# A change to a kernel

A Trainium2 kernel in Tile. Each change is traced through the code before it is run; then its result is given, and at the end why.

## The inputs

From the reference program:

~~~python
D_MODEL = 2048
BATCH = 1
SEQ = 256
DEPTH = 1
CHUNK = 64
N_META = 16
EPS = 1e-5
ALPHA = (2 * DEPTH) ** 0.25
BETA = (8 * DEPTH) ** -0.25
MIX_WIDTH = D_MODEL
MIX_A = MIX_WIDTH // 2
MIX_B = MIX_WIDTH - MIX_A
A_HEAD_DIM = 128
A_HEADS = MIX_A // A_HEAD_DIM
A_KV_RANK = 256
IDX_HEADS = 16
IDX_DIM = 64
TOPK_MAX = 256
Q_BLOCK = 128
REL_BUCKETS = 32
REL_MAX_DIST = 128
G_HEADS = 4
G_VAL_DIM = MIX_B // G_HEADS
G_KEY_DIM = G_VAL_DIM // 2
G_GATE_RANK = 16
G_GATE_NORM = 16.0
P_HEADS = 8
P_NKEYS = 128
P_NEXPERTS = P_NKEYS * P_NKEYS
P_QDIM = 256
P_TOPK = 16
P_BLOCK = 256
SPLITS = (A_HEADS * A_HEAD_DIM,
          A_KV_RANK,
          IDX_HEADS * IDX_DIM,
          IDX_DIM,
          IDX_HEADS,
          G_HEADS * G_KEY_DIM,
          G_HEADS * G_KEY_DIM,
          G_HEADS * G_VAL_DIM,
          G_GATE_RANK,
          G_HEADS * G_VAL_DIM)
IN_COLS = sum(SPLITS)
kernel_name = 'hybrid_dsa_gla_peer_stream_encoder'
_drawn_inputs = setup_inputs
def setup_inputs(seed: int = 0) -> dict:
    key = jax.random.key(seed)
    ks = jax.random.split(key, 20)
    f32 = jnp.float32
    def nrm(k, shape, scale):
        return jax.random.normal(k, shape, f32) * scale
    return {
        'x': nrm(ks[0], (BATCH, SEQ, D_MODEL), 1.0),
        'meta_tokens': nrm(ks[1], (N_META, D_MODEL), 1.0),
        'ln0_g': 1.0 + nrm(ks[2], (D_MODEL,), 0.02),
        'ln0_b': nrm(ks[3], (D_MODEL,), 0.02),
        'rel_bias': nrm(ks[4], (REL_BUCKETS, A_HEADS), 0.5),
        'w_in': nrm(ks[5], (DEPTH, D_MODEL, IN_COLS), D_MODEL ** -0.5),
        'w_uk': nrm(ks[6], (DEPTH, A_HEADS, A_KV_RANK, A_HEAD_DIM), A_HEAD_DIM ** -0.5),
        'w_uv': nrm(ks[7], (DEPTH, A_HEADS, A_KV_RANK, A_HEAD_DIM), A_KV_RANK ** -0.5),
        'w_gk2': nrm(ks[8], (DEPTH, G_GATE_RANK, G_HEADS * G_KEY_DIM), G_GATE_RANK ** -0.5),
        'b_gk': nrm(ks[9], (DEPTH, G_HEADS * G_KEY_DIM), 0.1),
        'gla_norm_g': 1.0 + nrm(ks[10], (DEPTH, G_VAL_DIM), 0.02),
        'w_out': nrm(ks[11], (DEPTH, MIX_WIDTH, D_MODEL), BETA * MIX_WIDTH ** -0.5),
        'ln1_g': 1.0 + nrm(ks[12], (DEPTH, D_MODEL), 0.02),
        'ln1_b': nrm(ks[13], (DEPTH, D_MODEL), 0.02),
        'w_pq': nrm(ks[14], (DEPTH, D_MODEL, P_HEADS * P_QDIM), D_MODEL ** -0.5),
        'sub_keys': nrm(ks[15], (DEPTH, P_HEADS, 2, P_NKEYS, P_QDIM // 2), (P_QDIM // 2) ** -0.5),
        'u_tab': nrm(ks[16], (DEPTH, P_NEXPERTS, D_MODEL), D_MODEL ** -0.5),
        'v_tab': nrm(ks[17], (DEPTH, P_NEXPERTS, D_MODEL), BETA * P_HEADS ** -0.5),
        'ln2_g': 1.0 + nrm(ks[18], (DEPTH, D_MODEL), 0.02),
        'ln2_b': nrm(ks[19], (DEPTH, D_MODEL), 0.02),
    }
def setup_inputs(seed=0):
    import zlib
    import numpy as np
    out = dict(_drawn_inputs(seed))
    spreads = {}
    factors = {'b_gk': 4.405, 'gla_norm_g': 19.332, 'ln2_g': 22.971, 'ln2_b': 23.523, 'rel_bias': 4.792}
    for name, (base, spread) in spreads.items():
        noise = np.random.default_rng([zlib.crc32(name.encode()), seed]).standard_normal(out[name].shape)
        drawn = base * np.exp(spread * noise) if base else spread * noise
        out[name] = __import__('jax').numpy.asarray(drawn.astype(out[name].dtype))
    for name, factor in factors.items():
        out[name] = (out[name] * factor).astype(out[name].dtype)
    return out
~~~

## The kernel

This version passes the check below. Parts that the changes do not touch are left out, as marked.

~~~python
from collections import deque
from contextlib import ExitStack
import numpy as np
import concourse.bass as bass
import concourse.tile as tile
from concourse import mybir
from concourse._compat import with_exitstack
F32 = mybir.dt.float32
F32R = mybir.dt.float32r
F16 = mybir.dt.float16
BF16 = mybir.dt.bfloat16
U8 = mybir.dt.uint8
U32 = mybir.dt.uint32
AF = mybir.ActivationFunctionType
ALU = mybir.AluOpType
AX = mybir.AxisListType
P = 128
D = 2048
KT = 16
NM = 16
S = 256
L = NM + S
EPS = 1e-5
ALPHA = 2.0 ** 0.25
NEG = -3.0e38
TOPK = 64
# ... lines 27 to 39 stand in the diff
    sm = ctx.enter_context(tc.tile_pool(name="sm", bufs=2))
    psp = ctx.enter_context(tc.tile_pool(name="psp", bufs=8, space=bass.MemoryType.PSUM))
    dram = ctx.enter_context(tc.tile_pool(name="dram", bufs=1, space=bass.MemoryType.DRAM))
    def psum():
        return psp.tile([P, 512], F32, name="ps")
    def tmp():
# ... lines 46 to 60 stand in the diff
            wait[0] = gap
            try:
                next(u)
                active.append(u)
            except StopIteration:
                pass
    def drain():
        while queue or active:
            step()
    pool_part = [0]
    def load(src):
        raw = st.tile([P, D], F32, name="raw", bufs=2)
# ... lines 73 to 76 left out
    def split(raw, pin=False):
        order = tc.keep_in_program_order if pin else lambda ins: ins
        wh = st.tile([P, D], F32R, name="wh", bufs=2)
        wl = st.tile([P, D], F32R, name="wl", bufs=2)
        cut = D - pool_part[0]
        H = D // 2
        nc.scalar.copy(out=wh[:, :H], in_=raw[:, :H])
        order(nc.vector.tensor_tensor(out=wl[:, :H], in0=raw[:, :H], in1=wh[:, :H].bitcast(F32), op=ALU.subtract))
        def rest():
            nc.scalar.copy(out=wh[:, H:], in_=raw[:, H:])
            if cut > H:
                order(nc.vector.tensor_tensor(out=wl[:, H:cut], in0=raw[:, H:cut], in1=wh[:, H:cut].bitcast(F32), op=ALU.subtract))
            if cut < D:
                nc.gpsimd.tensor_tensor(out=wl[:, cut:], in0=raw[:, cut:], in1=wh[:, cut:].bitcast(F32), op=ALU.subtract)
        rests.append(rest)
# ... lines 92 to 99 left out
    def run(tiles, after=()):
        srcs = [t[0] for t in tiles] + list(after)
        for i, (src, use) in enumerate(tiles):
            w = ahead.pop() if ahead else load_split(src)
            while rests:
                rests.pop()()
            if i + 1 < len(srcs):
                ahead.append(load_split(srcs[i + 1]))
            use(*w)
# ... lines 109 to 112 left out
    def project(wh, wl, hT, lo, hi):
        ps = psum()[:, :hi - lo]
        for kt in range(KT):
            ks = slice(kt * P, (kt + 1) * P)
            mm3(ps, wh[:, ks], wl[:, ks], hT[:, kt, 0, lo:hi], hT[:, kt, 1, lo:hi], kt == 0, kt == KT - 1)
# ... lines 118 to 120 left out
    def project_wide(wh, wl, hT):
        ps = psum()
        for kt in range(KT):
            wk, rk = wh[:, kt * P:(kt + 1) * P], wl[:, kt * P:(kt + 1) * P]
            if kt:
                nc.tensor.matmul(ps[:, :S], rk, hT[:, kt, 0, :S], start=False, stop=False)
            nc.tensor.matmul(ps.rearrange("p (x t) -> p x t", x=2), wk, hT[:, kt, :, :S], start=kt == 0, stop=kt == KT - 1)
            if kt == 0:
                nc.tensor.matmul(ps[:, :S], rk, hT[:, kt, 0, :S], start=False, stop=False)
            if kt % 4 == 3 and kt < KT - 1:
                tick(kt // 4)
        low, out = tmp(), tmp()
        nc.scalar.copy(out=low[:, :S], in_=ps[:, S:])
        nc.vector.tensor_tensor(out=out[:, :S], in0=ps[:, :S], in1=low[:, :S], op=ALU.add)
        return out[:, :S]
    ident = const.tile([P, P], F32, name="ident")
    lnp = const.tile([P, 4, KT], F32, name="lnp")
    nc.sync.dma_start(out=ident, in_=a["c_ident"])
# ... lines 139 to 142 left out
    def rsqrt_steps(out, v, scale):
        n, m = out.shape
        w = sm.tile([P, 3, 8], F32, name="rsq")
        vv, r, t = w[:n, 0, :m], w[:n, 1, :m], w[:n, 2, :m]
        nc.vector.tensor_scalar(out=vv, in0=v, scalar1=scale, scalar2=EPS, op0=ALU.mult, op1=ALU.add)
        nc.vector.tensor_scalar(out=t.bitcast(U32), in0=vv.bitcast(U32), scalar1=1, scalar2=None, op0=ALU.logical_shift_right)
        nc.vector.tensor_scalar(out=r.bitcast(U32), in0=t.bitcast(U32), scalar1=-1.0, scalar2=float(0x5F3759DF), op0=ALU.mult, op1=ALU.add)
        for it in range(3):
            if m == 1:
                nc.vector.scalar_tensor_tensor(out=t, in0=r, scalar=vv, in1=r, op0=ALU.mult, op1=ALU.mult)
            else:
                nc.vector.tensor_tensor(out=t, in0=vv, in1=r, op=ALU.mult)
                nc.vector.tensor_tensor(out=t, in0=t, in1=r, op=ALU.mult)
            nc.vector.tensor_scalar(out=t, in0=t, scalar1=-0.5, scalar2=1.5, op0=ALU.mult, op1=ALU.add)
# ... lines 157 to 174 left out
    mem = g.tile([P, 24576], F32, name="mem")
# ... lines 176 to 191 left out
    iqT, ckvT, aqT, yB = take(8, S), take(2, L), take(8, S), take(8, S)
    yA = aqT
    o = aqT.rearrange("p (t h) v -> p t h v", t=2)
    gkT, vG, gqT, b, kd = take(GW), take(3, 1024), take(4, S), take(GW), take(3, 512)
    AT = [take(4, P) for t in range(2)]
    rst = take(GW // 2).bitcast(BF16)
    wu2 = mem[:, off[0] - 9376:off[0] - 9376 + 2 * D]
    wu = [mem[:, off[0] - 9376 + D * i:off[0] - 9376 + D * (i + 1)] for i in range(2)]
# ... lines 200 to 207 left out
    xm, junk = arena[:NM, 4096:6144], mem[:NM, 12800:14848]
    xs = [arena[:, t * D:(t + 1) * D] for t in range(2)]
    xT = mem[:, 8000:8000 + KT * L].rearrange("p (k t) -> p k t", k=KT)
# ... lines 211 to 213 left out
    mvs = const.tile([P, 2, 3], F32, name="mvs")
    nc.gpsimd.memset(mvs, 1.0)
    part = sm.tile([P, 4], F32, name="part")
    nc.scalar.activation(out=junk, in_=xm, func=AF.Identity, accum_out=part[:NM, 0:1])
    nc.scalar.mul(out=part[:NM, 1:2], in_=part[:NM, 0:1], mul=-1.0 / D)
    nc.scalar.mul(out=mvs[:NM, 0, 2:3], in_=part[:NM, 0:1], mul=1.0 / D)
    nc.scalar.activation(out=junk, in_=xm, func=AF.Square, bias=part[:NM, 1:2], accum_out=part[:NM, 2:3])
    nc.scalar.mul(out=mvs[:NM, 1, 2:3], in_=part[:NM, 2:3], mul=1.0 / D)
    for t in range(2):
        stt = sm.tile([P, 4, 6], F32, name="bnst")
# ... lines 224 to 229 left out
    pss = [psum(), psum()]
    def spread(x):
        for i, (lo, n) in enumerate(((NM, P), (NM + P, P), (0, NM))):
            col = arena[:, 6144 + P * (2 * i + x):6144 + P * (2 * i + x + 1)]
            nc.scalar.copy(out=col[:n], in_=mvs[:n, x, i:i + 1].broadcast_to([n, P]))
            nc.tensor.matmul(pss[x][:, lo:lo + n], col[:n], ident[:n, :n], start=True, stop=True)
    spread(0)
    mean = tmp()
# ... lines 238 to 240 left out
    ahead.append(split(w0, True))
    hT = g.tile([P, KT, 2, L], F32R, name="actT")
    for kt in range(KT):
        if kt == 6:
            rests.pop()()
        xk, full = xT[:, kt], tmp()
        (nc.vector if kt % 4 == 0 else nc.gpsimd).tensor_tensor(out=xk, in0=xk, in1=mean, op=ALU.subtract)
        nc.vector.tensor_tensor(out=xk, in0=xk, in1=pss[1][:, :L], op=ALU.mult)
        nc.scalar.activation(out=full, in_=xk, func=AF.Identity, scale=lnp[:, 0, kt:kt + 1], bias=lnp[:, 1, kt:kt + 1])
# ... lines 250 to 253 left out
        nc.vector.tensor_tensor(out=hT[:, kt, 1], in0=full, in1=hT[:, kt, 0].bitcast(F32), op=ALU.subtract)
# ... lines 255 to 259 left out
    negI = const.tile([P, P], BF16, name="negI")
    flip = const.tile([P, P], F32, name="flip")
    wgk = const.tile([80, 512], F32, name="wgk")
    glp = const.tile([P, 6], F32, name="glp")
    lev = const.tile([P, 7, P], U8, name="lev")
    levf = mem[:, 11264:12160]
    nc.gpsimd.dma_start(out=wgk[64:80], in_=a["w_gk2"])
    nc.gpsimd.dma_start(out=glp, in_=a["gla_p"])
    bvd = dram.tile([8, 400], F32, name="bvd")
    def parameters():
        rb = yB[:32, 0, :8]
        nc.gpsimd.dma_start(out=rb, in_=a["rel_bias"])
        oneh = yB.rearrange("p h s -> p (h s)")[:32, 256:656]
        nc.gpsimd.dma_start(out=oneh, in_=a["c_bucket"])
        nc.gpsimd.dma_start(out=flip, in_=a["c_flip"])
        nc.gpsimd.dma_start(out=levf, in_=a["c_lev"])
        yield
        yield
        yield
        nc.scalar.mul(out=negI, in_=ident, mul=-1.0e30)
        ps = psum()
        nc.tensor.matmul(ps[:8, :400], rb, oneh, start=True, stop=True)
        yield
        bv = yB.rearrange("p h s -> p (h s)")[:8, 768:1168]
# ... lines 284 to 289 stand in the diff
        nc.vector.tensor_copy(out=ikT[:64], in_=ps[:64])
        nc.gpsimd.dma_start(out=ikT[64:], in_=ikT[:64])
        step()
    def index_weights():
        ps = psum()
        for t in range(2):
            nc.tensor.transpose(out=ps[:, t * 16:(t + 1) * 16], in_=misc[96:112, NM + t * P:NM + (t + 1) * P], identity=ident[96:112, 96:112])
        yield
        nc.vector.tensor_copy(out=iw, in_=ps[:, :32].rearrange("p (t i) -> p t i", t=2))
    def use_gk(h):
        def f(wh, wl):
            ps = project(wh, wl, hT, 0, L)
            m, x = gview(gkT)
            nc.scalar.copy(out=m[:, h], in_=ps[:, :NM])
            nc.scalar.copy(out=x[:, h], in_=ps[:, NM:])
            step()
        return f
    def use_gv(j):
        def f(wh, wl):
            ps = project(wh, wl, hT, 0, L)
            gvT = tmp()
            nc.scalar.copy(out=gvT, in_=ps)
            active.append(turn(j, gvT))
            step()
        return f
    def turn(j, gvT):
        yield
        ps = psum()
        for i, (k0, k1) in enumerate(KTILES):
            nc.tensor.transpose(out=ps[:k1 - k0, i * P:(i + 1) * P], in_=gvT[:, k0:k1], identity=ident)
# ... lines 320 to 322 left out
    def use_copy(dst, lo, scale=1.0):
        def f(wh, wl):
            nc.scalar.mul(out=dst, in_=project(wh, wl, hT, lo, L), mul=scale)
            step()
        return f
    def use_aq(h):
        def f(wh, wl):
            nc.scalar.mul(out=aqT[:, h], in_=project(wh, wl, hT, NM, L), mul=128.0 ** -0.5)
            for t in range(2):
                add(attend(h, t), 2)
            step()
        return f
    def use_go(j):
        def f(wh, wl):
            ps = project(wh, wl, hT, NM, L)
            sl = tmp()
            nc.scalar.activation(out=sl[:, :S], in_=ps, func=AF.Silu)
            nc.vector.tensor_tensor(out=yB[:, j], in0=yB[:, j], in1=sl[:, :S], op=ALU.mult)
            step()
        return f
    el = const.tile([P, 16], F32, name="el")
    def gates():
# ... lines 345 to 347 left out
        for h in range(4):
            ps = psum()
            nc.tensor.matmul(ps[:, :L], wgk[64:80, h * P:(h + 1) * P], misc[64:80], start=True, stop=True)
            pss.append(ps)
        yield
        for h, ps in enumerate(pss):
# ... lines 354 to 358 left out
        nc.scalar.activation(out=e1, in_=e1, func=AF.Exp, scale=-1.0)
        yield
        nc.scalar.activation(out=e1, in_=e1, func=AF.Ln, bias=1.0)
        yield
        yield
        nc.vector.scalar_tensor_tensor(out=zb, in0=zb, scalar=0.0, in1=e1, op0=ALU.min, op1=ALU.subtract)
        nc.vector.tensor_tensor_scan(out=b, data0=rst, data1=zb, initial=0.0, op0=ALU.mult, op1=ALU.add)
        yield
        e2 = ws[2]
        for lo, n, w in ((0, 4, NM), (XM, 16, 64)):
            v = cview(b[:, lo:lo + n * w], w)
            nc.vector.tensor_tensor(out=cview(e2[:, lo:lo + n * w], w), in0=v, in1=v[:, :, w - 1:w].broadcast_to([P, n, w]), op=ALU.subtract)
        yield
        nc.scalar.activation(out=e2, in_=e2, func=AF.Exp, scale=-1.0 / 16)
        nc.scalar.activation(out=el, in_=cview(bx, 64)[:, :, 63:64].rearrange("p c m -> p (c m)"), func=AF.Exp, scale=1.0 / 16)
    def decayed_keys():
        e2 = ws[2]
        nc.vector.tensor_tensor(out=e2, in0=e2, in1=gkT, op=ALU.mult)
# ... lines 377 to 379 left out
        for i in range(3):
            ps = psum()
            n = NM if i == 0 else P
            for h in range(4):
                src = e2m[:, h] if i == 0 else e2x[:, h, (i - 1) * P:i * P]
                nc.tensor.transpose(out=ps[:n, h * P:(h + 1) * P], in_=src, identity=ident)
            pss.append(ps[:n])
        yield
        for i, ps in enumerate(pss):
# ... lines 389 to 413 left out
        for t, ps in enumerate(pss):
# ... lines 415 to 423 left out
    def chunk(c):
# ... lines 425 to 435 left out
        for h, ps in enumerate(pss):
# ... lines 437 to 441 left out
        rows = slice(64 * (c % 2), 64 * (c % 2) + 64)
# ... lines 443 to 474 left out
        for hf, ps in enumerate(pss):
# ... lines 476 to 490 left out
        for h, ps in zip(hs, pss):
            nc.scalar.copy(out=band[:, h], in_=ps[:, :L])
    def keys(hs):
        pss = []
        for h in hs:
# ... lines 496 to 498 left out
            pss.append(ps)
        yield
        for h, ps in zip(hs, pss):
            nc.scalar.copy(out=kT[:, h], in_=ps[:, :L])
    def values(i):
        k0, k1 = KTILES[i]
        pss = []
        for c in range(2):
            ps = psum()
            for r in range(2):
                nc.tensor.matmul(ps[:k1 - k0], ckvT[:, r, k0:k1], wu[1][:, r * 1024 + c * 512:r * 1024 + (c + 1) * 512], start=r == 0, stop=r == 1)
            pss.append(ps)
        yield
        for c, ps in enumerate(pss):
            nc.scalar.copy(out=vA[:k1 - k0, i, c * 512:(c + 1) * 512], in_=ps[:k1 - k0])
    score = [sm.tile([P, L], F32, name="acc") for _ in range(2)]
    work = [sm.tile([P, L], F32, name="work") for _ in range(2)]
    nsel = [sm.tile([P, L], BF16, name="nsel") for _ in range(2)]
    def index_heads(t, hds):
# ... lines 518 to 520 left out
        for hd in hds:
            hs = slice(64 * (hd % 2), 64 * (hd % 2) + 64)
            ps = psum()
            nc.tensor.matmul(ps[:, :nk], iqT[hs, hd // 2, t * P:(t + 1) * P], ikT[hs, :nk], start=True, stop=True)
            pss.append(ps)
        yield
        rls = []
        for ps in pss:
            rl = tmp()
            nc.scalar.activation(out=rl[:, :nk], in_=ps[:, :nk], func=AF.Relu, scale=1.0 / 32.0)
            rls.append(rl)
        yield
        for hd, rl in zip(hds, rls):
            if hd == 0:
                nc.vector.tensor_scalar(out=acc[:, :nk], in0=rl[:, :nk], scalar1=iw[:, t, 0:1], scalar2=None, op0=ALU.mult)
            else:
                nc.vector.scalar_tensor_tensor(out=acc[:, :nk], in0=rl[:, :nk], scalar=iw[:, t, hd:hd + 1], in1=acc[:, :nk], op0=ALU.mult, op1=ALU.add)
    def choose(t):
# ... lines 539 to 541 left out
        for i in range(TOPK // 8):
            m8 = sm.tile([P, 8], F32, name="m8")
# ... lines 544 to 548 left out
        nc.vector.tensor_tensor(out=nsel[t][:, :nk], in0=wk[:, :nk], in1=acc[:, :nk], op=ALU.is_equal)
    def attend(h, t):
        nk = KTILES[t + 1][1]
        qs = slice(t * P, (t + 1) * P)
        ps = psum()
# ... lines 554 to 556 left out
        lg = tmp()
        mx = sm.tile([P, 4], F32, name="mx", bufs=4)
        nc.vector.tensor_tensor_reduce(out=lg[:, :nk], in0=ps[:, :nk], in1=band[:, h, L - nk:], scale=1.0, scalar=NEG,
                                       op0=ALU.add, op1=ALU.max, accum_out=mx[:, 0:1])
        nc.vector.tensor_scalar(out=mx[:, 1:2], in0=mx[:, 0:1], scalar1=-1.0, scalar2=None, op0=ALU.mult)
        yield
        nc.scalar.activation(out=lg[:, :nk], in_=lg[:, :nk], func=AF.Exp, bias=mx[:, 1:2], accum_out=mx[:, 2:3])
        yield
        nc.vector.reciprocal(out=mx[:, 3:4], in_=mx[:, 2:3])
        nc.vector.tensor_scalar(out=lg[:, :nk], in0=lg[:, :nk], scalar1=mx[:, 3:4], scalar2=None, op0=ALU.mult)
        yield
        pst = psum()
        for i in range(t + 2):
            k0, k1 = KTILES[i]
            nc.tensor.transpose(out=pst[:k1 - k0, i * P:(i + 1) * P], in_=lg[:, k0:k1], identity=ident)
        yield
        pT = sm.tile([P, 3, P], F32, name="pT")
# ... lines 574 to 576 left out
        ps = psum()
# ... lines 578 to 581 left out
        nc.vector.tensor_copy(out=yA[:, h, qs], in_=ps[:, :P])
    xr = wu2.rearrange("p (t d) -> p t d", t=2)
    def affine(dst, i, row):
        nc.gpsimd.dma_start(out=row, in_=a["ln_rows"][i:i + 1, :].broadcast_to([P, D]))
        for t in range(2):
            nc.gpsimd.tensor_tensor(out=dst[:, t], in0=dst[:, t], in1=row, op=ALU.mult if i % 2 == 0 else ALU.add)
    def residual():
        nc.gpsimd.dma_start(out=xr, in_=a["x"].rearrange("(t p) d -> p t d", p=P))
        for t in range(2):
            nc.vector.tensor_scalar(out=xr[:, t], in0=xr[:, t], scalar1=mvs[:, 0, t:t + 1], scalar2=mvs[:, 1, t:t + 1], op0=ALU.subtract, op1=ALU.mult)
        affine(xr, 0, mem[:, 18784:20832])
        affine(xr, 1, mem[:, 20832:22880])
# ... lines 594 to 599 stand in the diff
    add(decayed_keys(), 3)
    run([(w_in[5 + h], use_copy(gqT[:, h], NM, 128.0 ** -0.5)) for h in range(4)], [w_in[9]])
    for li, s_ in ((6, 0), (0, 32), (1, 16), (2, 8), (3, 4), (4, 2), (5, 1)):
        add(level(li, s_), 4)
    run([(w_in[9 + j], use_gv(j)) for j in range(8)], [w_in[17]])
    add(queries_decayed(), alone=True)
    for c in range(4):
        add(chunk(c), alone=True)
    add(out_norm(), alone=True)
    for h in range(4):
        add(out_transposed(h), alone=h == 0)
    add(load_bands(), alone=True)
    run([(w_in[17 + j], use_copy(iqT[:, j], NM)) for j in range(8)], [w_in[25]])
    run([(w_in[25 + j], use_copy(ckvT[:, j], 0)) for j in range(2)], [w_in[27]])
    for t in range(2):
# ... lines 615 to 617 left out
        add(choose(t), alone=True)
    for i in range(3):
        add(values(i))
    run([(w_in[27 + j], use_go(j)) for j in range(8)], [w_in[35]])
    drain()
    residual()
    run([(w_in[35 + j], use_aq(j)) for j in range(8)], [w_out[2]])
    yT = g.tile([P, KT, 2, L], F32R, name="actT")
    def split_y(src, k0):
        for i in range(4):
            ks, js = slice(k0 + 2 * i, k0 + 2 * i + 2), slice(2 * i, 2 * i + 2)
            nc.scalar.copy(out=yT[:, ks, 0, :S], in_=src[:, js])
            nc.vector.tensor_tensor(out=yT[:, ks, 1, :S], in0=src[:, js], in1=yT[:, ks, 0, :S].bitcast(F32), op=ALU.subtract)
    pm = {}
    st1 = [sm.tile([P, 4, 6], F32, name="bnst") for _ in range(2)]
    QS = (2, 3, 0, 1)
    def use_out(c, q):
        first, last = q == QS[0], q == QS[3]
        def f(wh, wl):
            if first:
                pm[c] = [psum(), psum()]
                if c == 0:
                    split_y(yB, 8)
            if q == QS[2] and c == 0:
                drain()
                split_y(yA, 0)
            for t, k in [(t, k) for t in range(2) for k in range(4)]:
                ts_, ks = slice(t * P, (t + 1) * P), slice(k * 512, (k + 1) * 512)
                kt = 4 * q + k
                nc.tensor.matmul(pm[c][t], yT[:, kt, 0, ts_], wh[:, ks], start=first and k == 0, stop=False)
                nc.tensor.matmul(pm[c][t], yT[:, kt, 0, ts_], wl[:, ks], start=False, stop=False)
                nc.tensor.matmul(pm[c][t], yT[:, kt, 1, ts_], wh[:, ks], start=False, stop=last and k == 3)
                if k % 2:
                    tick(2 * t + k // 2)
                if last and k == 3:
                    cs = slice(c * 512, (c + 1) * 512)
                    nc.vector.scalar_tensor_tensor(out=xr[:, t, cs], in0=xr[:, t, cs], scalar=ALPHA, in1=pm[c][t], op0=ALU.mult, op1=ALU.add)
                    stats(st1[t], xr[:, t], P, c)
                    if c == 3:
                        normalize(st1[t], xr[:, t], P)
        return f
    w_pq = a["w_pq"]
    run([(w_out[4 * c + q], use_out(c, q)) for c in range(4) for q in QS], [w_pq[0]])
    hT = g.tile([P, KT, 2, L], F32R, name="actT")
    for kt in range(KT):
        ps = psum()
        for t in range(2):
            nc.tensor.transpose(out=ps[:, t * P:(t + 1) * P], in_=xr[:, t, kt * P:(kt + 1) * P], identity=ident)
# ... lines 666 to 694 stand in the diff
        nc.vector.match_replace(out=wk[:, :n], in_to_replace=v[:, :8], in_values=src, imm_value=-3.2e38)
        nc.vector.max(out=v[:, 8:], in_=wk[:, :n])
        nc.vector.max_index(out=i[:, :8], in_max=v[:, :8], in_values=src)
        nc.vector.max_index(out=i[:, 8:], in_max=v[:, 8:], in_values=wk[:, :n])
    qh = {}
    def use_pq(j):
        def f(wh, wl):
            qh[j] = tmp()
            nc.scalar.copy(out=qh[j][:, :S], in_=project(wh, wl, hT, 0, S))
            if j % 2:
                for t in range(2):
                    active.append(scores(j // 2, t))
            step()
        return f
    def scores(h, t):
        yield
        ps = psum()
# ... lines 712 to 720 stand in the diff
        for c in range(2):
            top16(v16[:, c], ix[:, t, c, hs], sc[:, c * P:(c + 1) * P], P)
            yield
        cand = sm.tile([P, 256], F32, name="cand", tag="work")
        nc.vector.tensor_tensor(out=cand.rearrange("p (a b) -> p a b", a=16), in0=v16[:, 0].unsqueeze(2).broadcast_to([P, 16, 16]),
# ... lines 726 to 799 stand in the diff
            step()
        return f
    def block(j):
        return max(k for k in range(len(BLOCKS)) if STARTS[k] <= j)
    pv = []
    st2 = [sm.tile([P, 4, 6], F32, name="bnst") for _ in range(2)]
    wv = {}
    def weigh(j):
        gt = gts[(j // 2) % 2]
        nc.sync.dma_start(out=gt, in_=gd[j:j + 2].rearrange("j p t -> p j t"))
        bk = block(j)
        buf, i = act[bk % 2], j - STARTS[bk]
        nc.vector.tensor_tensor(out=gt, in0=gt, in1=buf[:, i:i + 2], op=ALU.mult)
        for k in range(2):
            wh_ = g.tile([P, S], F32R, name="vwh", bufs=2)
            wl_ = g.tile([P, S], F32R, name="vwl", bufs=2)
            nc.scalar.copy(out=wh_, in_=gt[:, k])
            nc.vector.tensor_tensor(out=wl_, in0=gt[:, k], in1=wh_.bitcast(F32), op=ALU.subtract)
            wv[j + k] = wh_, wl_
    def use_v(j):
        bk = block(j)
        i, last = j - STARTS[bk], j == STARTS[bk] + BLOCKS[bk] - 1
        def half(t, tiles):
            ts_ = slice(t * P, (t + 1) * P)
            for c in range(4):
                cs = slice(c * 512, (c + 1) * 512)
                if c % 2:
                    tick(2 * t + c // 2)
                for jj, (vh, vl) in tiles:
                    wh_, wl_ = wv[jj]
                    mm3(pv[t * 4 + c], wh_[:, ts_], wl_[:, ts_], vh[:, cs], vl[:, cs], jj == STARTS[bk], jj == j and last)
                if last:
                    dst = acc[:, t, cs]
                    if bk == 0:
                        nc.vector.scalar_tensor_tensor(out=dst, in0=dst, scalar=ALPHA, in1=pv[t * 4 + c], op0=ALU.mult, op1=ALU.add)
# ... lines 835 to 838 left out
        def f(*v):
            if j % 2 == 0:
                weigh(j)
            if i == 0:
                pv[:] = [psum() for _ in range(8)]
            half(0, [(j, v)])
            if j == P - 2:
                kept.append((j, v))
            elif j == P - 1:
                ln2_finish(0)
                half(1, kept + [(j, v)])
                ln2_finish(1)
            else:
                half(1, [(j, v)])
        return f
    kept = []
    row2 = [mem[:, D * i:D * (i + 1)] for i in range(2)]
    def ln2_finish(t):
        mv = sm.tile([P, 2], F32, name="bnmv")
        nc.vector.bn_aggr(out=mv, in_=st2[t])
        rsqrt_eps(mv[:, 1:2], mv[:, 1:2], 1.0)
        nb_ = sm.tile([P, 1], F32, name="nb")
        nc.vector.scalar_tensor_tensor(out=nb_, in0=mv[:, 0:1], scalar=-1.0, in1=mv[:, 1:2], op0=ALU.mult, op1=ALU.mult)
        for q in (3, 0, 1, 2):
            cs = slice(q * 512, (q + 1) * 512)
            dst, gr, br = acc[:, t, cs], row2[0][:, cs], row2[1][:, cs]
            if q == 3:
                nc.scalar.activation(out=dst, in_=dst, func=AF.Identity, scale=mv[:, 1:2], bias=nb_)
                nc.gpsimd.tensor_tensor(out=dst, in0=dst, in1=gr, op=ALU.mult)
                nc.gpsimd.tensor_tensor(out=dst, in0=dst, in1=br, op=ALU.add)
            else:
                nc.vector.scalar_tensor_tensor(out=dst, in0=dst, scalar=mv[:, 0:1], in1=gr, op0=ALU.subtract, op1=ALU.mult)
# ... lines 871 to 891 stand in the diff
            for t in range(2):
                for c in range(4):
# ... lines 894 to 912 stand in the diff
        if last:
            for i in range(2):
# ... lines 915 to 923 stand in the diff
    j, i = np.arange(P)[:, None], np.arange(P)[None, :]
    m = []
    for s in (32, 16, 8, 4, 2, 1):
        m.append((j // (2 * s) == i // (2 * s)) & (j % (2 * s) < s) & (i % (2 * s) >= s))
    m.append(j == i)
    return np.ascontiguousarray(np.stack(m, 1).astype(np.float32).reshape(P, 7 * P))
def bucket_onehot():
    rel = np.arange(400) - 271
    n = np.abs(rel)
    nf = np.maximum(n, 1).astype(np.float32)
    large = 8 + (np.log(nf / np.float32(8)) / np.float32(np.log(16.0)) * np.float32(8)).astype(np.int32)
    b = np.where(rel > 0, 16, 0) + np.where(n < 8, n, np.minimum(large, 15))
    return (b[None, :] == np.arange(32)[:, None]).astype(np.float32)
def layouts(i):
    f = lambda v: np.ascontiguousarray(v)
# ... lines 939 to 941 left out
    o["x_t"] = f(np.concatenate([o["meta_tokens"], o["x"]], 0).reshape(L, KT, P).transpose(2, 1, 0))
    rows = np.stack([i["ln0_g"], i["ln0_b"], i["ln1_g"][0], i["ln1_b"][0], i["ln2_g"][0], i["ln2_b"][0]])
    o["ln_rows"] = f(rows)
    o["lnp"] = f(rows[:4].reshape(4, KT, P).transpose(2, 0, 1))
    w = i["w_in"][0]
    off = np.cumsum((0, 1024, 256, 1024, 64, 16, 512, 512, 1024, 16, 1024))
    names = ("aq", "ckv", "iq", "ik", "iw", "gq", "gk", "gv", "gr", "go")
    c = {n: w[:, off[j]:off[j + 1]] for j, n in enumerate(names)}
    z = np.zeros((D, 16), w.dtype)
    misc = np.concatenate([c["ik"], c["gr"], z, c["iw"], z], 1)
    allw = np.concatenate([misc, c["gk"], c["gq"], c["gv"], c["iq"], c["ckv"], c["go"], c["aq"]], 1)
    n = allw.shape[1] // P
    o["w_in"] = f(allw.reshape(KT, P, n, P).transpose(2, 1, 0, 3).reshape(n, P, D))
    o["rel_bias"] = i["rel_bias"]
    o["w_uk"] = f(i["w_uk"][0].reshape(8, 2, P, P).transpose(2, 1, 0, 3).reshape(P, D))
    o["w_uv"] = f(i["w_uv"][0].reshape(8, 2, P, P).transpose(2, 1, 0, 3).reshape(P, D))
    o["w_out"] = f(i["w_out"][0].reshape(4, 4, P, 4, 512).transpose(3, 0, 2, 1, 4).reshape(4, 4, P, D))
    o["w_pq"] = f(i["w_pq"][0].reshape(KT, P, 16, P).transpose(2, 1, 0, 3).reshape(16, P, D))
# ... lines 960 to 966 stand in the diff
    o["c_lev"] = level_masks()
    o["c_bucket"] = bucket_onehot()
    o["c_ident"] = np.eye(P, dtype=np.float32)
    return o
def kernel(**inputs):
    import concourse.bacc as bacc
    from concourse.bass_utils import run_bass_kernel_spmd
    nc = bacc.Bacc("TRN2", target_bir_lowering=False, num_devices=1)
    arrays = layouts({k: np.asarray(v) for k, v in inputs.items()})
    aps = {n: nc.dram_tensor(n, v.shape, mybir.dt.from_np(v.dtype), kind="ExternalInput").ap() for n, v in arrays.items()}
    aps["out"] = nc.dram_tensor("out", (S, D), F32, kind="ExternalOutput").ap()
# ... lines 978 to 980 left out
    return np.asarray(r.results[0]["out"]).reshape(1, S, D)
~~~

## The check

Each version is built for the chip and then run in the instruction-level simulator with its race detector on. The run must end, and the outputs must be finite and agree with the reference within bounds. A version can fail by a data race, a semaphore race, a deadlock, NaN or inf, wrong values, a read of memory that it has not written, or a refusal by the build. The simulator fills memory that was never written with NaN and refuses most reads of bytes that still belong to an earlier tile. Tile gives a tile its slot at its first write; tiles of one tag take their slots in the order in which the code first writes them, while other ready work may be reordered; a deadlock over slots is found when the kernel is built. The race detector takes semaphore waits and drains, with what follows from them, as order. Queue order serves between TensorE's matmuls and transposes, except in the row-tile case below; on another engine it does not order a compute instruction's write after an earlier compute instruction's read, whatever the distance. It also counts as data races, when nothing orders them, two engines on one PSUM bank and 32-partition quadrant, reads included; two matmuls from different row tiles of one tiling mode into one bank and quadrant; and two Pool instructions in which different Q7 cores both read or both write the same 16 partitions, the cores being counted from each operand's start partition. A wait on an engine's compute instruction covers its earlier compute instructions. Most reads of SBUF or PSUM bytes last written under another tensor's name are refused, padding included.

## Change 1, to the kernel above

~~~diff
--- before.py
+++ after.py
@@ -27,13 +27,16 @@
 KTILES = ((0, 16), (16, 144), (144, 272))
 XM = 4 * NM
 GW = 4 * L
-BLOCKS = (18, 18, 16, 16, 16, 16, 16, 12)
+BLOCKS = (24, 24, 24, 24, 20, 12)
 STARTS = tuple(sum(BLOCKS[:i]) for i in range(len(BLOCKS)))
 POOL_PART = 1024
+NPOOL = 6
+GAP, GAP2 = 5, 5
 @with_exitstack
 def hybrid_layer(ctx: ExitStack, tc: tile.TileContext, a: dict):
     nc = tc.nc
-    ctx.enter_context(tc.manual_schedule(engines={mybir.EngineType.Pool}))
+    pool_order = tc.manual_schedule(engines={mybir.EngineType.Pool})
+    pool_order.__enter__()
     const = ctx.enter_context(tc.tile_pool(name="const", bufs=1))
     st = ctx.enter_context(tc.tile_pool(name="st", bufs=1))
     g = ctx.enter_context(tc.tile_pool(name="g", bufs=1))
@@ -46,15 +49,17 @@
         return sm.tile([P, L], F32, name="tmp", bufs=8)
     queue = deque()
     active = []
+    beside = []
     wait = [0]
     def add(gen, gap=1, alone=False):
         queue.append((gen, gap, alone))
     def step():
-        for u in list(active):
-            try:
-                next(u)
-            except StopIteration:
-                active.remove(u)
+        for units in (beside, active):
+            for u in list(units):
+                try:
+                    next(u)
+                except StopIteration:
+                    units.remove(u)
         wait[0] -= 1
         if queue and wait[0] <= 0 and (not queue[0][2] or not active):
             u, gap, _ = queue.popleft()
@@ -284,6 +289,15 @@
         nc.vector.tensor_copy(out=bv, in_=ps[:8, :400])
         nc.gpsimd.dma_start(out=bvd, in_=bv)
         nc.gpsimd.tensor_copy(out=lev.rearrange("p l i -> p (l i)"), in_=levf)
+    gd = dram.tile([P, P, S], F32, name="gd")
+    def zero_fill():
+        z = mem[:, 24064:24576]
+        nc.gpsimd.memset(z, 0.0)
+        rows = gd.rearrange("(n a) p t -> n p a t", a=8)
+        for n in range(16):
+            nc.sync.dma_start(out=rows[n], in_=z[:, :S].unsqueeze(1).broadcast_to([P, 8, S]))
+            for _ in range(8):
+                yield
     def use_misc(wh, wl):
         ps = project(wh, wl, hT, 0, L)
         nc.scalar.copy(out=misc, in_=ps)
@@ -594,6 +608,7 @@
     w_out = [a["w_out"][c, q] for c in range(4) for q in range(4)]
     run([(w_in[0], use_misc)], [w_in[1]])
     add(gates())
+    beside.append(zero_fill())
     add(index_weights())
     add(parameters())
     run([(w_in[1 + h], use_gk(h)) for h in range(4)], [w_in[5]])
@@ -666,29 +681,19 @@
         to_split(ps[:, :S], kt, 2, hT, S)
     acc = xr
     assert off[0] - 9376 == 14688
-    stage = mem[:, :8192].rearrange("p (i t) -> p i t", t=P)
-    act = [mem[:, lo:lo + 4608].rearrange("p (j t) -> p j t", t=S) for lo in (8192, 18784)]
-    ohs = []
-    for i in range(2):
-        v = mem[:, 12800 + 640 * i:13440 + 640 * i].bitcast(F16)
-        ohs.append((v[:, :512].rearrange("p (i t) -> p i t", t=4), v[:, 512:768].rearrange("p (i t) -> p i t", t=4),
-                    v[:, 768:1280].rearrange("p (x i t) -> p x i t", x=2, t=4)))
-    gts = [mem[:, lo:lo + 512].rearrange("p (j t) -> p j t", t=S) for lo in (14080, 23392)]
-    eqs = [mem[:, 1024 * i:1024 * i + 1024].bitcast(F16).rearrange("p (a k) -> p a k", a=16) for i in range(2)]
-    io16 = mem[:, 2048:3072].bitcast(F16).rearrange("p (a k) -> p a k", a=16)
-    pcs = [mem[:, 3072 + 128 * i:3200 + 128 * i] for i in range(2)]
-    pfs = [mem[:, 3328 + 128 * i:3456 + 128 * i].bitcast(F16).rearrange("p (x k) -> p x k", x=2) for i in range(2)]
-    sels = [mem[:, 3584 + 256 * t:3840 + 256 * t].rearrange("p (x k) -> p x k", x=2) for t in range(2)]
-    skT = mem[:, 4096:6144]
-    tv = mem[:, 23392:23648].rearrange("p (t k) -> p t k", t=2)
-    pos = mem[:, 23648:23904].bitcast(U32).rearrange("p (t k) -> p t k", t=2)
-    ix = mem[:, 23904:24416].bitcast(U32).rearrange("p (t c k) -> p t c k", t=2, c=2)
-    nc.gpsimd.dma_start(out=skT, in_=a["sub_keys"])
-    iof = tmp()
-    nc.gpsimd.dma_start(out=iof[:, :P], in_=a["c_iota"])
-    iot = const.tile([P, P, 4], F16, name="iot")
-    nc.vector.tensor_copy(out=iot, in_=iof[:, :P].unsqueeze(2).broadcast_to([P, P, 4]))
-    nc.vector.tensor_copy(out=io16, in_=iof[:, :16].unsqueeze(2).broadcast_to([P, 16, P]))
+    act = [mem[:, lo:lo + 6144].rearrange("p (j t) -> p j t", t=S) for lo in (0, 6144)]
+    scs = mem[:, 18784:22880].rearrange("p (i k) -> p i k", i=16)
+    tv = mem[:, 22880:23136].rearrange("p (t k) -> p t k", t=2)
+    pos = mem[:, 23136:23392].bitcast(U32).rearrange("p (t k) -> p t k", t=2)
+    ix = mem[:, 23392:23904].bitcast(U32).rearrange("p (t c k) -> p t c k", t=2, c=2)
+    rows = mem[:, 23904:24160].bitcast(U32).rearrange("p (t k) -> p t k", t=2)
+    gts = [mem[:, lo:lo + 512].rearrange("p (j t) -> p j t", t=S) for lo in (14080, 12288)]
+    skT = mem[:, 6144:8192]
+    nc.sync.dma_start(out=skT, in_=a["sub_keys"])
+    iof = const.tile([P, 18], F32, name="iof")
+    nc.sync.dma_start(out=iof, in_=a["c_iota"])
+    io16 = const.tile([P, 16, 16], F16, name="io16")
+    nc.vector.tensor_copy(out=io16, in_=iof[:, :16].unsqueeze(2).broadcast_to([P, 16, 16]))
     def top16(v, i, src, n):
         wk = sm.tile([P, 256], F32, name="wk", tag="acc")
         nc.vector.max(out=v[:, :8], in_=src)
@@ -712,9 +717,13 @@
         for c in range(2):
             nc.tensor.matmul(ps[:, c * P:(c + 1) * P], qh[2 * h + c][:, t * P:(t + 1) * P], skT[:, (2 * h + c) * P:(2 * h + c + 1) * P], start=True, stop=True)
         yield
-        sc = mem[:, 18784 + 256 * (2 * h + t):19040 + 256 * (2 * h + t)]
+        sc = scs[:, 2 * h + t]
         nc.scalar.copy(out=sc, in_=ps[:, :256])
-        add(choose_experts(h, t, sc), 4)
+        add(choose_experts(h, t, sc), GAP)
+        if t == 1:
+            add(weights(h))
+            for tt in range(2):
+                add(place(h, tt), GAP2)
     def choose_experts(h, t, sc):
         v16 = sm.tile([P, 2, 16], F32, name="v16")
         hs = slice(h * 16, (h + 1) * 16)
@@ -726,74 +735,44 @@
                                 in1=v16[:, 1].unsqueeze(1).broadcast_to([P, 16, 16]), op=ALU.add)
         yield
         top16(tv[:, t, hs], pos[:, t, hs], cand, 256)
-    def expert_weights(t):
-        tvt = tv[:, t].rearrange("p (h k) -> p h k", k=16)
-        z = sm.tile([P, 8], F32, name="z")
-        nc.vector.tensor_copy(out=z.unsqueeze(2), in_=tvt[:, :, 0:1])
-        nc.vector.tensor_tensor(out=tvt, in0=tvt, in1=z.unsqueeze(2).broadcast_to([P, 8, 16]), op=ALU.subtract)
-        yield
-        nc.scalar.activation(out=tv[:, t], in_=tv[:, t], func=AF.Exp)
-        yield
-        z = sm.tile([P, 8], F32, name="z")
-        nc.vector.tensor_reduce(out=z, in_=tvt, axis=AX.X, op=ALU.add)
-        nc.vector.reciprocal(out=z, in_=z)
-        nc.vector.tensor_tensor(out=tvt, in0=tvt, in1=z.unsqueeze(2).broadcast_to([P, 8, 16]), op=ALU.mult)
-    def expert_index(t, c):
-        pc = pcs[c].bitcast(U32)
-        if c == 0:
-            nc.vector.tensor_scalar(out=pc, in0=pos[:, t], scalar1=4, scalar2=None, op0=ALU.logical_shift_right)
-        else:
-            nc.vector.tensor_scalar(out=pc, in0=pos[:, t], scalar1=15, scalar2=None, op0=ALU.bitwise_and)
-        pf = pfs[c]
-        nc.vector.tensor_copy(out=pf[:, 0], in_=pc)
-        nc.vector.tensor_copy(out=pf[:, 1], in_=ix[:, t, c])
-        yield
-        eq = eqs[c]
-        nc.vector.tensor_tensor(out=eq, in0=pf[:, 0].unsqueeze(1).broadcast_to([P, 16, P]), in1=io16, op=ALU.is_equal)
-        yield
-        nc.vector.tensor_tensor(out=eq.rearrange("p a (h k) -> p a h k", k=16), in0=eq.rearrange("p a (h k) -> p a h k", k=16),
-                                in1=pf[:, 1].rearrange("p (h a) -> p a h", a=16).unsqueeze(3).broadcast_to([P, 16, 8, 16]), op=ALU.mult)
-        yield
-        nc.vector.tensor_reduce(out=sels[t][:, c], in_=eq.rearrange("p a k -> p k a"), axis=AX.X, op=ALU.add)
-    gi = const.tile([P, 4, S], F16, name="gi")
-    def expert_picks(t):
-        ts_ = slice(t * P, (t + 1) * P)
-        ps = psum()
-        nc.tensor.transpose(out=ps[:, :P], in_=sels[t][:, 0], identity=ident)
-        nc.tensor.transpose(out=ps[:, P:2 * P], in_=sels[t][:, 1], identity=ident)
-        nc.tensor.transpose(out=ps[:, 2 * P:3 * P], in_=tv[:, t], identity=ident)
-        yield
-        nc.vector.tensor_copy(out=gi[:, :2, ts_], in_=ps[:, :2 * P].rearrange("p (x t) -> p x t", x=2))
-        gs = tmp()
-        nc.scalar.mul(out=gs[:, :P], in_=ps[:, 2 * P:3 * P], mul=4096.0)
-        yield
-        nc.vector.tensor_copy(out=gi[:, 2, ts_], in_=gs[:, :P])
-        nc.vector.tensor_tensor(out=gi[:, 3, ts_], in0=gs[:, :P], in1=gi[:, 2, ts_], op=ALU.subtract)
-    gd = dram.tile([P, P, S], F32, name="gd")
-    def spread_weights(half, t0):
-        def bc(x, n):
-            return gi[:, x, t0:t0 + 4].unsqueeze(1).broadcast_to([P, n, 4])
-        o2, o1, og = ohs[(t0 // 4) % 2]
-        nc.vector.tensor_tensor(out=o2, in0=iot, in1=bc(1, P), op=ALU.is_equal)
-        nc.vector.tensor_tensor(out=o1, in0=iot[:, half * 64:half * 64 + 64], in1=bc(0, 64), op=ALU.is_equal)
-        for x in range(2):
-            nc.vector.tensor_tensor(out=og[:, x], in0=o1, in1=bc(2 + x, 64), op=ALU.mult)
-        yield
-        yield
-        ps = psum()
-        for k in range(4):
-            nc.tensor.matmul(ps[:, k * 64:(k + 1) * 64], o2[:, :, k], og[:, 0, :, k], start=True, stop=False)
-            nc.tensor.matmul(ps[:, k * 64:(k + 1) * 64], o2[:, :, k], og[:, 1, :, k], start=False, stop=True)
-        yield
-        tt = t0 % P
-        nc.scalar.mul(out=stage[:, :, tt:tt + 4], in_=ps[:, :256].rearrange("p (t i) -> p i t", t=4), mul=1.0 / 4096)
-        if tt == P - 4:
-            yield
-            for q in range(4):
-                nc.sync.dma_start(out=gd[half * 64 + 16 * q:half * 64 + 16 * q + 16, :, t0 - tt:t0 - tt + P].rearrange("i p t -> p i t"),
-                                  in_=stage[:, 16 * q:16 * q + 16])
-                for _ in range(4 if t0 < P else 3):
-                    yield
+    def weights(h):
+        hs = slice(h * 16, (h + 1) * 16)
+        z = sm.tile([P, 2, 2], F32, name="z")
+        nc.scalar.mul(out=z[:, :, 0:1], in_=tv[:, :, h * 16:h * 16 + 1], mul=-1.0)
+        for t in range(2):
+            nc.scalar.activation(out=tv[:, t, hs], in_=tv[:, t, hs], func=AF.Exp, bias=z[:, t, 0:1], accum_out=z[:, t, 1:2])
+        yield
+        nc.vector.reciprocal(out=z[:, :, 1:2], in_=z[:, :, 1:2])
+        nc.vector.tensor_tensor(out=tv[:, :, hs], in0=tv[:, :, hs], in1=z[:, :, 1:2].broadcast_to([P, 2, 16]), op=ALU.mult)
+    scattered = []
+    flat = gd.rearrange("i p (t x) -> (i p t) x", x=1)
+    def place(h, t):
+        hs = slice(h * 16, (h + 1) * 16)
+        lo = 12800 + 512 * t
+        pc = mem[:, lo:lo + 32].bitcast(U32).rearrange("p (c k) -> p c k", c=2)
+        pf = mem[:, lo + 32:lo + 64].bitcast(F16).rearrange("p (c k) -> p c k", c=4)
+        sel = mem[:, lo + 64:lo + 128].rearrange("p (c k) -> p c k", c=4)
+        eq = mem[:, lo + 128:lo + 384].bitcast(F16).rearrange("p (c a k) -> p c a k", c=2, a=16)
+        nc.vector.tensor_scalar(out=pc[:, 0], in0=pos[:, t, hs], scalar1=4, scalar2=None, op0=ALU.logical_shift_right)
+        nc.vector.tensor_scalar(out=pc[:, 1], in0=pos[:, t, hs], scalar1=15, scalar2=None, op0=ALU.bitwise_and)
+        nc.vector.tensor_copy(out=pf[:, 2:], in_=ix[:, t, :, hs])
+        nc.vector.tensor_copy(out=pf[:, :2], in_=pc)
+        yield
+        nc.vector.tensor_tensor(out=eq, in0=pf[:, :2].unsqueeze(2).broadcast_to([P, 2, 16, 16]), in1=io16.unsqueeze(1).broadcast_to([P, 2, 16, 16]), op=ALU.is_equal)
+        nc.vector.tensor_tensor(out=eq, in0=eq, in1=pf[:, 2:].unsqueeze(3).broadcast_to([P, 2, 16, 16]), op=ALU.mult)
+        yield
+        nc.vector.tensor_reduce(out=sel[:, :2], in_=eq.rearrange("p c a k -> p c k a"), axis=AX.X, op=ALU.add)
+        yield
+        nc.vector.scalar_tensor_tensor(out=sel[:, 2], in0=sel[:, 0], scalar=float(P), in1=sel[:, 1], op0=ALU.mult, op1=ALU.add)
+        nc.vector.tensor_scalar(out=rows[:, t, hs], in0=sel[:, 2], scalar1=float(S), scalar2=iof[:, 16 + t:17 + t], op0=ALU.mult, op1=ALU.add)
+        yield
+        for k in range(h * 16, h * 16 + 16):
+            s = nc.gpsimd.indirect_dma_start(out=flat, out_offset=bass.IndirectOffsetOnAxis(ap=rows[:, t, k:k + 1], axis=0),
+                                             in_=tv[:, t, k:k + 1], in_offset=None, compute_op=ALU.add)
+            for h2, t2, other in scattered:
+                if t2 != t or h2 == h:
+                    tc.declare_no_dep(s.ins, other.ins, reason="other tokens or other experts")
+            scattered.append((h, t, s))
     def use_u(dst, wide):
         def f(wh, wl):
             nc.scalar.activation(out=dst, in_=project_wide(wh, wl, hT) if wide else project(wh, wl, hT, 0, S), func=AF.Gelu_apprx_tanh)
@@ -871,21 +850,17 @@
                 nc.vector.scalar_tensor_tensor(out=dst, in0=dst, scalar=mv[:, 1:2], in1=br, op0=ALU.mult, op1=ALU.add)
             (nc.scalar if q % 2 else nc.sync).dma_start(out=a["out"][t * P:(t + 1) * P, cs], in_=dst)
     u_tab, v_tab = a["u_tab"], a["v_tab"]
+    pool_order.__exit__(None, None, None)
     pool_part[0] = POOL_PART
-    run([(w_pq[j], use_pq(j)) for j in range(16)], [u_tab[0]])
+    run([(w_pq[j], use_pq(j)) for j in range(NPOOL)], [w_pq[NPOOL]])
+    pool_part[0] = 0
+    run([(w_pq[j], use_pq(j)) for j in range(NPOOL, 16)], [u_tab[0]])
     for _ in range(3):
         step()
-    for t in range(2):
-        add(expert_weights(t), 1, alone=t == 0)
-    for t in range(2):
-        for c in range(2):
-            add(expert_index(t, c), 5)
-    for t in range(2):
-        add(expert_picks(t), 2 + 2 * t)
     def affines():
-        rows = [mem[:, 18784 + D * i:18784 + D * (i + 1)] for i in range(2)]
+        rows = [mem[:, 8192 + D * i:8192 + D * (i + 1)] for i in range(2)]
         for i in range(2):
-            nc.gpsimd.dma_start(out=rows[i], in_=a["ln_rows"][2 + i:3 + i, :].broadcast_to([P, D]))
+            nc.sync.dma_start(out=rows[i], in_=a["ln_rows"][2 + i:3 + i, :].broadcast_to([P, D]))
         for _ in range(4):
             yield
         for row, op in zip(rows, (ALU.mult, ALU.add)):
@@ -894,19 +869,13 @@
                     cs = slice(c * 512, (c + 1) * 512)
                     nc.vector.tensor_tensor(out=acc[:, t, cs], in0=acc[:, t, cs], in1=row[:, cs], op=op)
                     yield
-    for t0 in range(0, S, 4):
-        add(spread_weights(0, t0), 18 if t0 == P - 4 else 1)
-        if t0 == 16:
-            add(affines())
+    add(affines())
     def u_tiles(k):
         return [(u_tab[STARTS[k] + i], use_u(act[k % 2][:, i], k > 1)) for i in range(BLOCKS[k])]
     nb = len(BLOCKS)
     uu = u_tiles(0) + u_tiles(1)
-    run(uu[:-4], [uu[-4][0]])
-    pool_part[0] = 0
-    run(uu[-4:], [v_tab[0]])
+    run(uu, [v_tab[0]])
     drain()
-    pool_part[0] = 0
     for k in range(nb):
         more = k + 2 < nb
         last = k + 1 == nb
@@ -915,9 +884,6 @@
                 nc.sync.dma_start(out=row2[i], in_=a["ln_rows"][4 + i:5 + i, :].broadcast_to([P, D]))
         run([(v_tab[j], use_v(j)) for j in range(STARTS[k], STARTS[k] + BLOCKS[k])], [] if last else [u_tab[STARTS[k + 2]] if more else v_tab[STARTS[k + 1]]])
         if more:
-            if k < 2:
-                for t0 in range(k * P, k * P + P, 4):
-                    add(spread_weights(1, t0), 1)
             run(u_tiles(k + 2), [v_tab[STARTS[k + 1]]])
             drain()
 def level_masks():
@@ -960,7 +926,7 @@
     o["sub_keys"] = f(i["sub_keys"][0].transpose(3, 0, 1, 2).reshape(P, D))
     o["u_tab"] = f(i["u_tab"][0].reshape(P, P, KT, P).transpose(0, 3, 2, 1).reshape(P, P, D))
     o["v_tab"] = i["v_tab"][0].reshape(P, P, D)
-    o["c_iota"] = np.ascontiguousarray(np.broadcast_to(np.arange(P, dtype=np.float32), (P, P)))
+    o["c_iota"] = f(np.concatenate([np.broadcast_to(np.arange(16, dtype=np.float32), (P, 16)), np.arange(S, dtype=np.float32).reshape(2, P).T], 1))
     o["w_gk2"] = i["w_gk2"][0]
     o["gla_p"] = f(np.concatenate([i["b_gk"][0].reshape(4, P), i["gla_norm_g"][0].reshape(2, P)], 0).T)
     o["c_flip"] = np.ascontiguousarray(np.eye(P, dtype=np.float32)[::-1])
~~~

### Trace

1. Hunks in order.
- Constants: `BLOCKS = (24, 24, 24, 24, 20, 12)`, `NPOOL`, `GAP`, `GAP2`; the Pool manual schedule becomes an object that is left by hand.
- `step()` also advances a `beside` list.
- `gd` is made earlier; `zero_fill` writes it from `mem[:, 24064:24576]` over the sync queue.
- `beside.append(zero_fill())`.
- The expert area of `mem` is laid out anew; `iof` and `io16` are const tiles.
- `scores` also queues `weights` and `place`.
- The one-hot matmuls give way to `weights(h)` and `place(h, t)`, which scatters with accumulate into `gd`.
- Pool order ends before `w_pq`; the `w_pq` run is split at 6; affine rows move to 8192..12288; the later spread calls go.
- `c_iota` becomes [128, 18].

2. Blocks. The sum is 24·4+20+12 = 128, starts 0, 24, 48, 72, 96, 116, all even, so `weigh(j)` never straddles a block. A block of 24 takes 24·256 = 6144 words, matching `act` at 0 and 6144. With nb = 6, k=3 builds block 5 in `act[1]`, k=4 takes `v_tab[STARTS[5]]`, and `row2` (0..4096) lies in `act[0]`, consumed at k=4. Indices hold.

3. Map of `mem`: act 0..12288; gts[1] 12288..12800; place scratch 12800..13184 and 13312..13696; gts[0] 14080..14592; xr 14688..18784; scs 18784..22880; tv to 23136; pos to 23392; ix to 23904; rows to 24160. Three overlaps in time remain: rows against z, skT (6144..8192) against act[1], affine rows against act[1].

4. Is z free while `zero_fill` runs? `assert off[0] - 9376 == 14688` gives off[0] = 24064, exactly where z starts, so no `take` reaches it, and the printed literals stop at 22880 during that phase. The memset on Pool precedes the first DMA and writes z under `mem`. Each trip covers rows 8n..8n+7 of `gd` on all 128 p; n = 0, 7, 15 give 0..7, 56..63, 120..127. All of `gd` is covered.

5. Are all sixteen DMAs traced before `rows` overwrites 24064..24160? The last needs the 121st step after the append. `tick` is left out; its step count can be bounded from the old code: old affine rows at 18784 lay under old act[1], first written by u tile 18, while roughly 55 queue slots preceded their last read. That fits only if every tick steps, so a tile gives 4 steps. Before the first `drain()` there are 4+4+8+8+2+8 = 34 tiles, about 136 steps, then the drain, 32 steps of `use_aq` and 64 ticks of `use_out`. The fill is traced well before `w_pq`.

6. Queue timing in `w_pq`, counting steps from 1. Tile j ends at step 4j+4. Scores of head h become active at 8h+8, multiply at 8h+9, and queue at 8h+10. Gaps per head are 5+5+1+5+5 = 21, so head h is popped from 10+21h on. `choose_experts(h,1)` starts at s+5 and ends at s+8; `weights(h)` starts at s+10 and finishes at s+11, in the active loop before `place(h,0)` is popped at s+11; the scatter is at s+15. `place(h,1)` follows at s+16. Producers always precede consumers. Head 7 queues at step 66, inside the three extra steps (65 to 67), so it is ahead of `affines`. skT is last read at 65, before u tile 24 touches 6144.

7. Do the affine rows collide with act[1]? A start that late looks dangerous. `affines` is popped at 10+168 = 178. Its first call issues the loads; the calls at 179 to 181 yield; 182 to 197 do the 16 operations, row 0 at 182..189 and row 1 at 190..197. U tile m writes after step 67+4m+3. Act[1] index 8 (word 8192) is tile 32, after step 198. Row 0 is finished at 189, row 1 (from 10240) is first overwritten by tile 40, and the loads at 178 precede tile 32. The suspicion closes.

8. `weights`. `top16` is sorted, so `tv[:, :, h*16]` is the maximum; z[...,0] = −max is the exp bias, and z[...,1] is the accumulated sum. [P,2,1] broadcasts to [P,2,16]. Column 0 is read before the exp replaces it; Tile orders the engines.

9. `place`. pc 2·16 words = 32; pf 64 fp16 = 32 words; sel 64; eq 512 fp16 = 256 words. All match their slices. io16[a,k] = a; `eq` is 1 where a equals pos>>4 or pos&15, multiplied by ix at a, then reduced over a. Indices up to 127 are exact in fp16; the reduction writes fp32. Row = (i1·128+i2)·256 + t·128 + p, at most 4194303, under 2^24 and exact in the fp32 ALU, the last term from `iof[:, 16+t]`, where c_iota holds t·128+p. It equals the `flat` index of gd[i1, i2, token]. Operands have at most three free dims, as in the removed [P,16,8,16] product.

10. The scatter. It is indirect and accumulating, issued from GpSimd; the Trainium skill's DMA page ties accumulate to SWDGE. It also says that indices must be unique within one DMA: each partition has its own token, so they are. It warns that two accumulates on the same bytes need a semaphore wait between them. `if t2 != t or h2 == h` drops the edge only for other tokens or for another k of one head. Other tokens never share an element; within one head the sixteen candidate pairs are distinct (v16 and cand positions distinct), so experts differ. Same t, different h, where an expert can repeat, keeps its edge.

11. Could dropping an edge to the nearest writer lose an older one? (1,0,0) drops (0,1,15) but needs (0,0,k). The loop visits all of `scattered`, and nothing is declared between (1,0,0) and (0,0,k). Whether the history keeps every writer is builder behaviour that no printed line shows. The same holds for `weigh`'s read and for whether the detector takes real or whole-range addresses. The risk stays open.

12. Zero fill before scatter, and scatter before `weigh`, are accesses of the one tile `gd`, with no declaration between them. The last scatter is traced near step 178, before `run(uu, ...)` ends and `weigh(0)` is traced.

13. Pool split: w_pq[6] is split ahead with part 1024, and its `cut` is bound in the closure; later tiles use cut = D, so `wl` is complete either way. SBUF shrinks: iot (1 KiB) and gi (2 KiB) go, under 1 KiB comes. PSUM keeps 8 slots; drains precede each set of 8 `pv` tiles, and the removed spread held none across them. Leaving the manual schedule early frees Pool's order; no printed line relies on that order afterwards.

14. Weighing. Layout, timing, index arithmetic and shapes close. The riskiest new access is the accumulating scatter with dropped edges; it closes on `if t2 != t or h2 == h`, which matches exactly the pairs with disjoint elements. What remains is how dependencies and the detector treat those DMAs, a possible data race. The forecast is a pass.

Verdict before the run: it passes the check (chance of passing: 72 in 100).

### Result

The version passed the check.

## Why change 1 passed

A near version produced NaN or inf:

~~~text
NonfiniteError: gd_256 has 65536 nan elements, 100%
~~~

From that version to this one:

~~~diff
--- before.py
+++ after.py
@@ -50,13 +50,15 @@
     queue = deque()
     active = []
+    beside = []
     wait = [0]
     def add(gen, gap=1, alone=False):
         queue.append((gen, gap, alone))
     def step():
-        for u in list(active):
-            try:
-                next(u)
-            except StopIteration:
-                active.remove(u)
+        for units in (beside, active):
+            for u in list(units):
+                try:
+                    next(u)
+                except StopIteration:
+                    units.remove(u)
         wait[0] -= 1
         if queue and wait[0] <= 0 and (not queue[0][2] or not active):
@@ -607,4 +609,5 @@
     run([(w_in[0], use_misc)], [w_in[1]])
     add(gates())
+    beside.append(zero_fill())
     add(index_weights())
     add(parameters())
~~~

Each scatter is `indirect_dma_start(... compute_op=ALU.add)` into `flat`, a view of `gd`. It adds to what stands there, and `weigh` then reads whole rows of `gd`, so every element needs a zero first. Only `zero_fill` writes those zeros, and it is a generator: it does nothing until stepped. `beside.append(zero_fill())` registers it, and `for units in (beside, active)` advances it on every step.

The near version lacks both and has no other printed caller of `zero_fill`, so `gd` holds only the simulator's NaN, and NaN plus a weight stays NaN. The message counts 65536 elements, all NaN. `gd` has 128·128·256 = 4194304; 65536 is 2·128·256, the size of `gd[j:j+2]` in `weigh`. That load is the likely reader; the message does not name it.

The separate list also matters: `not active` ignores `beside`, so `alone` entries need not wait for the fill. But `drain()` does not wait for it either. The fill must therefore reach its sixteenth DMA, on the 121st advance, through steps made before the scatters. Deciding rules: the accumulate and generator lines come from the code, the NaN fill from the stated check.

The trace in hindsight. The forecast was right. Steps 4, 5 and 12 decided it: full coverage of `gd`, all sixteen trips traced early, fill before scatter before `weigh`. Step 5's four steps per tile were inferred, since `tick` is left out; the times in steps 6 and 7 rest on that guess.

Step 13 is false in "drains precede each set of 8 `pv` tiles": for k = 4, `more` is 6 < 6, false, so no drain stands before block 5's set. Nothing is queued then, so it is harmless.

Recounting confirms 121, 21 per head, 178, 182..197, 198 and 4194303. The pass shows only that no race was reported in this run with the dropped edges; it does not settle step 11's doubt whether the history keeps every writer, and accumulates in flight together on a chip were not run.

To carry over. When a change replaces full writes of a DRAM buffer by accumulating scatters, check that the zero fill is registered with whatever advances it, covers every element later read, and issues its last write before the first scatter; a generator that is only defined writes nothing.
